# A change to a kernel

A Trainium2 kernel in Tile. Each change is traced through the code before it is run; then its result is given, and at the end why.

## The reference

~~~python
import math
import jax, jax.numpy as jnp
from jax import lax
import numpy as np
D_MODEL = 2048
BATCH = 1
SEQ = 256
DEPTH = 1
N_HEADS = 16
QK_NOPE_DIM = 128
ROPE_DIM = 64
V_HEAD_DIM = 128
Q_LORA_RANK = 512
KV_LORA_RANK = 512
MLA_WIDTH = N_HEADS * V_HEAD_DIM
CONV_WIDTH = D_MODEL
CONV_K = 3
ROPE_THETA = 10000.0
RMS_EPS = 1e-6
BLOCK_Q = 128
IN_SPLIT = [
    Q_LORA_RANK,
    KV_LORA_RANK,
    ROPE_DIM,
    MLA_WIDTH,
    CONV_WIDTH,
    CONV_WIDTH,
    CONV_WIDTH,
    CONV_WIDTH,
    D_MODEL,
    D_MODEL,
]
IN_TOTAL = sum(IN_SPLIT)
kernel_name = "hybrid_mla_shortconv_gated_merge"
def _rmsnorm(x, g):
    xf = x.astype(jnp.float32)
    r = lax.rsqrt(jnp.mean(xf * xf, axis=-1, keepdims=True) + RMS_EPS)
    return (xf * r * g.astype(jnp.float32)).astype(x.dtype)
def _rope_tables(positions):
    inv_freq = ROPE_THETA ** (-jnp.arange(0, ROPE_DIM, 2, dtype=jnp.float32) / ROPE_DIM)
    ang = positions.astype(jnp.float32)[..., None] * inv_freq
    return jnp.cos(ang), jnp.sin(ang)
def _apply_rope(x, cos, sin):
    xf = x.astype(jnp.float32)
    x1, x2 = jnp.split(xf, 2, axis=-1)
    out = jnp.concatenate([x1 * cos - x2 * sin, x1 * sin + x2 * cos], axis=-1)
    return out.astype(x.dtype)
def _causal_mla_attention(q_nope, q_rope, k_nope, k_rope, v):
    b, s, h, _ = q_nope.shape
    nb = s // BLOCK_Q
    scale = 1.0 / math.sqrt(QK_NOPE_DIM + ROPE_DIM)
    qn_blocks = q_nope.reshape(b, nb, BLOCK_Q, h, QK_NOPE_DIM).transpose(1, 0, 2, 3, 4)
    qr_blocks = q_rope.reshape(b, nb, BLOCK_Q, h, ROPE_DIM).transpose(1, 0, 2, 3, 4)
    key_pos = jnp.arange(s, dtype=jnp.int32)
    def one_block(args):
        qn, qr, blk = args
        sc = (jnp.einsum('bqhd,bkhd->bhqk', qn, k_nope)
              + jnp.einsum('bqhr,bkr->bhqk', qr, k_rope)).astype(jnp.float32) * scale
        q_pos = blk * BLOCK_Q + jnp.arange(BLOCK_Q, dtype=jnp.int32)
        mask = key_pos[None, :] <= q_pos[:, None]
        sc = jnp.where(mask[None, None], sc, -jnp.inf)
        p = jax.nn.softmax(sc, axis=-1).astype(v.dtype)
        return jnp.einsum('bhqk,bkhd->bqhd', p, v)
    out = lax.map(one_block, (qn_blocks, qr_blocks, jnp.arange(nb, dtype=jnp.int32)))
    return out.transpose(1, 0, 2, 3, 4).reshape(b, s, h, V_HEAD_DIM)
def setup_inputs(seed: int = 0) -> dict:
    key = jax.random.key(seed)
    ks = jax.random.split(key, 16)
    f32 = jnp.float32
    def w(k, shape, fan_in):
        return jax.random.normal(k, shape, f32) * (fan_in ** -0.5)
    def gain(k, n):
        return 1.0 + 0.02 * jax.random.normal(k, (n,), f32)
    x = jax.random.normal(ks[0], (BATCH, SEQ, D_MODEL), f32)
    start = jax.random.randint(ks[1], (BATCH, 1), 0, 1024, dtype=jnp.int32)
    positions = start + jnp.arange(SEQ, dtype=jnp.int32)[None, :]
    return {
        "x": x,
        "positions": positions,
        "pre_norm_g": gain(ks[2], D_MODEL),
        "w_in": w(ks[3], (D_MODEL, IN_TOTAL), D_MODEL),
        "q_a_norm_g": gain(ks[4], Q_LORA_RANK),
        "w_q_b": w(ks[5], (Q_LORA_RANK, N_HEADS * (QK_NOPE_DIM + ROPE_DIM)), Q_LORA_RANK),
        "kv_a_norm_g": gain(ks[6], KV_LORA_RANK),
        "w_kv_b": w(ks[7], (KV_LORA_RANK, N_HEADS * (QK_NOPE_DIM + V_HEAD_DIM)), KV_LORA_RANK),
        "conv_w": w(ks[8], (CONV_K, CONV_WIDTH), CONV_K),
        "w_o_mla": w(ks[9], (MLA_WIDTH, D_MODEL), MLA_WIDTH),
        "w_o_conv": w(ks[10], (CONV_WIDTH, D_MODEL), CONV_WIDTH),
        "w_out": w(ks[11], (D_MODEL, D_MODEL), D_MODEL),
        "post_norm_g": gain(ks[12], D_MODEL),
    }
def reference(x, positions, pre_norm_g, w_in, q_a_norm_g, w_q_b, kv_a_norm_g, w_kv_b,
              conv_w, w_o_mla, w_o_conv, w_out, post_norm_g):
    b, s, _ = x.shape
    cos, sin = _rope_tables(positions)
    for _layer in range(DEPTH):
        h = _rmsnorm(x, pre_norm_g)
        proj = jnp.einsum('bsd,de->bse', h, w_in)
        cuts = [int(c) for c in np.cumsum(IN_SPLIT)[:-1]]
        (q_a, c_kv, k_rope, z_mla, c_in, b_gate, c_gate, z_conv,
         g_mla, g_conv) = jnp.split(proj, cuts, axis=-1)
        q = jnp.einsum('bsr,re->bse', _rmsnorm(q_a, q_a_norm_g), w_q_b)
        q = q.reshape(b, s, N_HEADS, QK_NOPE_DIM + ROPE_DIM)
        q_nope, q_rope = q[..., :QK_NOPE_DIM], q[..., QK_NOPE_DIM:]
        kv = jnp.einsum('bsr,re->bse', _rmsnorm(c_kv, kv_a_norm_g), w_kv_b)
        kv = kv.reshape(b, s, N_HEADS, QK_NOPE_DIM + V_HEAD_DIM)
        k_nope, v = kv[..., :QK_NOPE_DIM], kv[..., QK_NOPE_DIM:]
        q_rope = _apply_rope(q_rope, cos[:, :, None, :], sin[:, :, None, :])
        k_rope = _apply_rope(k_rope, cos, sin)
        attn = _causal_mla_attention(q_nope, q_rope, k_nope, k_rope, v)
        attn = attn.reshape(b, s, MLA_WIDTH) * jax.nn.silu(z_mla)
        y_mla = jnp.einsum('bse,ed->bsd', attn, w_o_mla)
        u = c_gate * c_in
        u_pad = jnp.pad(u, ((0, 0), (CONV_K - 1, 0), (0, 0)))
        conv = sum(conv_w[k] * u_pad[:, k:k + s] for k in range(CONV_K))
        y_conv = jnp.einsum('bse,ed->bsd', b_gate * conv * jax.nn.silu(z_conv), w_o_conv)
        merged = jax.nn.sigmoid(g_mla) * y_mla + jax.nn.sigmoid(g_conv) * y_conv
        out = jnp.einsum('bsd,de->bse', merged, w_out)
        x = x + _rmsnorm(out, post_norm_g)
    return x
_drawn_inputs = setup_inputs
def setup_inputs(seed=0):
    import zlib
    import numpy as np
    out = dict(_drawn_inputs(seed))
    spreads = {}
    factors = {'q_a_norm_g': 8.0, 'kv_a_norm_g': 8.0, 'post_norm_g': 4.103}
    for name, (base, spread) in spreads.items():
        noise = np.random.default_rng([zlib.crc32(name.encode()), seed]).standard_normal(out[name].shape)
        drawn = base * np.exp(spread * noise) if base else spread * noise
        out[name] = __import__('jax').numpy.asarray(drawn.astype(out[name].dtype))
    for name, factor in factors.items():
        out[name] = (out[name] * factor).astype(out[name].dtype)
    return out
~~~

## The kernel

This version passes the check below. Parts that the changes do not touch are left out, as marked.

~~~python
import math
from contextlib import ExitStack
import numpy as np
import concourse.bass as bass
import concourse.tile as tile
from concourse import mybir
from concourse._compat import with_exitstack
from concourse.masks import make_causal_mask, make_identity
F32 = mybir.dt.float32
F32R = mybir.dt.float32r
I32 = mybir.dt.int32
AF = mybir.ActivationFunctionType
ALU = mybir.AluOpType
PSUM = bass.MemoryType.PSUM
P = 128
S = 256
NT = S // P
D = 2048
KD = D // P
H = 16
DN = 128
DR = 64
DV = 128
R = 512
KR = R // P
HG = 2
NG = H // HG
HV = 4
NV = H // HV
EPS = 1e-6
SCALE = 1.0 / math.sqrt(DN + DR)
MASKED = -3e38
UNIT = 2048
LINE = 32
HALF = UNIT // 2
SQ = S // 4
XW = S + R
PV = {}
# ... lines 39 to 45 left out
PV_N = _at
def _two_pi():
    from fractions import Fraction
    return Fraction("6.28318530717958647692528676655900576839433879875021164195")
def _parts_exact(bits, n):
    from fractions import Fraction
    x = _two_pi()
    out = []
    for _ in range(n):
        e = math.frexp(float(x))[1]
        q = Fraction(2) ** (e - bits)
        c = (x / q).__floor__() * q
        out.append(float(c))
        x -= c
    return out
FINE = _parts_exact(9, 7)
COARSE = _parts_exact(16, 3)
_terms = [(2.0**29 * c, 0, c) for c in FINE] + [(2.0**14 * c, 1, c) for c in FINE]
TERMS = [(w, c) for m, w, c in sorted(_terms, reverse=True) if m > 2.0**-29]
@with_exitstack
def tile_layer(ctx: ExitStack, tc: tile.TileContext, xw, w0, xb, x, pos, pvec, post_g, wc, wz, wcv, wkr, wqk, wqr, wv, cwr, wsq, xf, out):
    nc = tc.nc
    def matmul(*a, **kw):
        return tc.keep_in_program_order(nc.tensor.matmul(*a, **kw))
    const = ctx.enter_context(tc.tile_pool(name="const", bufs=1))
    top = ctx.enter_context(tc.tile_pool(name="top", bufs=1, side="right"))
    ssq = top.tile([P, NT, LINE // 2], F32, name="ssq")
    part = top.tile([P, LINE], F32, name="part")[:, :NT]
    row_s = [top.tile([P, LINE], F32, name=f"fss{t}")[:, :1] for t in range(NT)]
    row_r = [top.tile([P, LINE], F32, name=f"frr{t}")[:, :1] for t in range(NT)]
    ident = top.tile([P, P], F32, name="ident")
    top.tile([P, 184 - P], F32, name="top_pad")
    wpool = ctx.enter_context(tc.tile_pool(name="wpool", bufs=1))
    psum = ctx.enter_context(tc.tile_pool(name="psum", bufs=1, space=PSUM))
    dram = ctx.enter_context(tc.tile_pool(name="dram", bufs=1, space=bass.MemoryType.DRAM))
    plan = []
    def add(ap, width=UNIT):
        plan.append((ap, width))
        return len(plan) - 1
# ... lines 85 to 94 left out
    order = []
# ... lines 96 to 118 left out
    def load_raw(i):
        ap, w = plan[i]
        t = early.get(i)
        if t is None:
            t = wpool.tile([P, UNIT], F32, name=f"raw{i}", tag="raw", bufs=3)
# ... lines 124 to 140 left out
    def split_unit(i):
        t, w = raws.pop(i), plan[i][1]
        parts = []
        if i == u_kr:
            t = t[:, :w].rearrange("p (k c) -> p k c", k=KD)
            for h in range(2):
                both = wpool.tile([P, HALF], F32R, name=f"whi{i}_{h}", tag="whi", bufs=5)
# ... lines 148 to 153 left out
        if i <= u_qa[-1]:
            hi, lo = (wpool.tile([P, HALF], F32R, name=f"{o}{i}", tag=o, bufs=5) for o in ("whi", "wlo"))
# ... lines 156 to 162 left out
        for h in range(0, w, HALF):
            n = min(HALF, w - h)
            if u_out[3, 0] <= i < u_out[3, 3]:
                both = spool.tile([P, 2, HALF], F32R, name=f"whl{i}_{h}", tag=LAST[len(last_parts)], bufs=1)
                last_parts.append(both)
                hi, lo = both[:, 0, :], both[:, 1, :]
            else:
                hi = wpool.tile([P, HALF], F32R, name=f"whi{i}_{h}", tag="whi", bufs=5)
                lo = wpool.tile([P, HALF], F32R, name=f"wlo{i}_{h}", tag="wlo", bufs=5)
# ... lines 172 to 174 left out
    def ahead(i, raw=3, split=1):
        while done["raw"] < min(i + raw, done["end"]):
            load_raw(done["raw"])
            done["raw"] += 1
        while done["split"] < min(i + 1 + split, done["end"]):
            while done["raw"] <= done["split"]:
                load_raw(done["raw"])
                done["raw"] += 1
            split_unit(done["split"])
            done["split"] += 1
    def take(i):
        ahead(i)
        return pieces(splits.pop(i))
    def pieces(parts):
        def piece(j, n):
            o = j * n
            h, o = o // HALF, o % HALF
            return parts[h][0][:, o : o + n], parts[h][1][:, o : o + n]
        return piece
    def bank(name, tag="mm", bufs=4):
        return psum.tile([P, 512], F32, name=name, tag=tag, bufs=bufs)
    def product(ps, a, b, first, last, **kw):
        (ah, al), (bh, bl) = a, b
        matmul(ps, ah, bh, start=first, stop=False, **kw)
        matmul(ps, ah, bl, start=False, stop=False, **kw)
        matmul(ps, al, bh, start=False, stop=last, **kw)
    def products(items, **kw):
        for ps, (ah, al), (bh, _), first, _ in items:
            matmul(ps, ah, bh, start=first, stop=False, **kw)
            matmul(ps, al, bh, start=False, stop=False, **kw)
        for ps, (ah, _), (_, bl), _, last in items:
            matmul(ps, ah, bl, start=False, stop=last, **kw)
    def first_parts(blocks):
        for ps, w, both, first, _ in blocks:
            matmul(ps[:, :], w[0], both, start=first, stop=False)
    def second_parts(blocks):
        for ps, w, both, _, last in blocks:
            matmul(ps[:, :S], w[1], both[:, :S], start=False, stop=last)
    def split_act(hi, lo, src, keep=False, later=False):
        a = nc.scalar.activation(hi, src, AF.Copy)
        b = nc.vector.tensor_tensor(lo, src, hi.bitcast(F32), op=ALU.subtract)
        if keep:
            tc.keep_in_program_order(a)
        if keep or later:
            tc.keep_in_program_order(b)
    pv = const.tile([P, -(-PV_N // LINE) * LINE + S], F32, name="pv")
    nc.scalar.dma_start(out=pv[:, :], in_=pvec)
    x_first = pv[:, -(-PV_N // LINE) * LINE :]
    def col(name, k=0):
        o, _ = PV[name]
        return pv[:, o + k : o + k + 1]
    const.tile([P, P], F32, name="place")
    mhalf = const.tile([P, 1], F32, name="mhalf")
    nc.gpsimd.memset(mhalf[:, :], -0.5)
    hpi = const.tile([P, 1], F32, name="hpi")
    nc.gpsimd.memset(hpi[:, :], math.pi / 2)
    warm = const.tile([P, 1], F32, name="warm")
    nc.scalar.activation(warm[:, :], mhalf[:, :], AF.Sigmoid)
    idle = bank("idle", tag="st", bufs=1)
    one = nc.const_aps.tensor(1.0, [P, P], F32)
    for _ in range(8):
        matmul(idle[:, :P], one, one, start=True, stop=True)
    const.tile([P, LINE - 8 + 112 + P], F32, name="const_pad")
    cos_t = const.tile([P, S], F32, name="cos_t")
    sin_t = const.tile([P, S], F32, name="sin_t")
    r_x = const.tile([P, S], F32, name="r_x")
    r_both = const.tile([P, LINE], F32, name="r_both")
    nc.gpsimd.memset(r_both[:, :], 0.0)
    r_col, r_sq = r_both[:, :NT], r_both[:, NT : 2 * NT]
    main = ctx.enter_context(ExitStack())
    hp = main.enter_context(tc.tile_pool(name="hp", bufs=1, reuse_waits="tile"))
    def both_tile(n, i):
        return hp.tile([P, 4, 2 * S], F32R, name=f"{n}_both{i}", tag=f"both{i}", bufs=1)
    class Both:
        def __init__(self, n):
            self.tiles = [both_tile(n, i) for i in range(4)]
        def __getitem__(self, key):
            p, k, s = key
            return self.tiles[k // 4][p, k % 4, s]
    x_both = Both("x")
    fstack = ctx.enter_context(ExitStack())
    fp = fstack.enter_context(tc.tile_pool(name="fp", bufs=1, side="right"))
    at_f = fp.tile([P, H, S], F32, name="at_f")
    cv_f = fp.tile([P, KD, S], F32, name="cv_f")
    bstack = ctx.enter_context(ExitStack())
    bp = bstack.enter_context(tc.tile_pool(name="bp", bufs=1, side="right"))
    estack = main.enter_context(ExitStack())
    early_pool = estack.enter_context(tc.tile_pool(name="early_pool", bufs=1))
    lstack = ctx.enter_context(ExitStack())
    lp = lstack.enter_context(tc.tile_pool(name="lp", bufs=1, side="right"))
    qa = lp.tile([P, KR, 2 * S], F32R, name="qa")
    ckv = lp.tile([P, KR, 2 * S], F32R, name="ckv")
    kr = bp.tile([P, 2, S], F32R, name="kr")
    mask = bp.tile([P, 3 * P], F32, name="mask")
    nc.gpsimd.memset(mask[:, :], 0.0)
    for o in (0, 2 * P):
        make_causal_mask(nc, mask[:, o : o + P], mask_val=MASKED)
    lat_f = {n: at_f[:, 4 * i : 4 * i + 4, :].rearrange("p (t k) s -> p t (k s)", t=NT) for i, n in enumerate(("qa", "ckv"))}
    kr_f, kr_g = at_f[:, 8, :], at_f[:, 9, :]
# ... lines 274 to 277 left out
    def temp(name, shape=(P, S), dt=F32, bufs=2, tag=None):
        tag, n = tag or name.rstrip("0123456789_"), shape[-1]
        if n % LINE == 0:
            return bp.tile(list(shape), dt, name=name, tag=tag, bufs=bufs)
        return bp.tile([P, -(-n // LINE) * LINE], dt, name=name, tag=tag, bufs=bufs)[:, :n]
    def turned(src, via, n, far=None, queue=nc.gpsimd):
        via = via[:, : P * n]
        v = via.rearrange("p (q k x) -> p q k x", q=4, k=n)
        nc.vector.transpose(v.rearrange("p q k x -> p k q x"), src)
        if far is None:
            far = dram.tile([P, P * n], F32, name="far", tag=f"far{n}", bufs=4)[:, :]
        def go():
            f = far.rearrange("(q y) (i m) -> i y q m", q=4, i=4)
            for i in range(4):
                m = via[32 * i : 32 * i + 32, :].rearrange("y (q m) -> y q m", q=4)
                tc.keep_in_program_order(queue.dma_start(out=f[i], in_=m))
        def come(dst):
            tc.keep_in_program_order(queue.dma_start(out=dst, in_=far))
        return go, come
    def by_rows(t, n):
        return t.rearrange("p (i k x) -> p k i x", i=4, k=n)
    def quarters(t):
        return t.rearrange("p k (i x) -> p k i x", i=4)
    def split_scaled(dst, src, k):
        if k < 3:
            a = nc.vector.tensor_scalar(dst[:, k, :S], src, col("pre_g", k), None, op0=ALU.mult)
        else:
            a = nc.scalar.activation(dst[:, k, :S], src, AF.Copy, scale=col("pre_g", k))
        tc.keep_in_program_order(a)
        tc.keep_in_program_order(
            nc.vector.scalar_tensor_tensor(
                dst[:, k, S:], src, col("pre_g", k), dst[:, k, :S].bitcast(F32), op0=ALU.mult, op1=ALU.subtract
            )
        )
    def squares(name, chunks):
        ss = temp(f"ss_{name}", (P, NT), tag="rms_s")
        for t, (src, junk) in enumerate(chunks):
            a = nc.scalar.activation(junk, src, AF.Square, accum_out=ss[:, t : t + 1])
            if name == "x":
                tc.keep_in_program_order(a)
        return ss
    def inverse_root(r, v):
        tc.keep_in_program_order(
            nc.gpsimd.tensor_tensor(r, v, mhalf[:, :].to_broadcast([P, NT]), op=ALU.pow)
        )
    def input_norm():
# ... lines 324 to 331 left out
        far = dram.tile([NT, S // NT], F32, name="far_r")
# ... lines 333 to 340 left out
    def whole(dst, ps):
        t = temp("half")
        nc.scalar.activation(t[:, :], ps[:, S:], AF.Copy)
        nc.vector.tensor_tensor(dst, ps[:, :S], t[:, :], op=ALU.add)
    def rows(dst):
        tc.keep_in_program_order(nc.vector.tensor_tensor(dst, dst, r_x[:, :], op=ALU.mult))
    for n, shape, bufs in (("qn_hi", (P, HG, S), 1), ("qn_lo", (P, HG, S), 1), ("kn", (P, 2, HG, S), 1), ("qr", (P, HG, S), 2)):
# ... lines 348 to 352 left out
    def tables():
        pi = tables_pi
        y, n1, n2, r = (temp(f"ta_{n}", (P, SQ), bufs=1) for n in "ymnr")
        def scale(*a, **kw):
            tc.keep_in_program_order(nc.gpsimd.tensor_scalar(*a, **kw))
        def minus(*a):
            tc.keep_in_program_order(nc.gpsimd.tensor_tensor(*a, op=ALU.subtract))
        tc.keep_in_program_order(nc.gpsimd.tensor_copy(y[:, :], pi[:, :]))
        scale(r[:, :], y[:, :], col("freq"), None, op0=ALU.mult)
        def less(r, n, c):
            scale(y[:, :], n[:, :], c, None, op0=ALU.mult)
            minus(r[:, :], r[:, :], y[:, :])
# ... lines 365 to 383 left out
        def copied(dst, src):
            tc.keep_in_program_order(nc.gpsimd.tensor_copy(dst, src))
# ... lines 386 to 396 left out
        yield
    def rope(src, dst, keep=False):
        a, b = temp("rp_a", bufs=1), temp("rp_b", bufs=1)
        first = nc.vector.tensor_tensor(a[:, :], src, cos_t[:, :], op=ALU.mult)
        if keep:
            tc.keep_in_program_order(first)
        for q in range(4):
            i, o = slice(32 * q, 32 * q + 32), slice(32 * (q ^ 1), 32 * (q ^ 1) + 32)
            nc.vector.tensor_tensor(b[o, :], src[i, :], sin_t[i, :], op=ALU.mult)
        nc.vector.tensor_tensor(dst, a[:, :], b[:, :], op=ALU.add)
    def latent_products(pss, k, w, wk):
        cols = [x_both[:, k, o : o + P] for o in (0, P, S, S + P)]
        wh, wl_ = w(wk, R)
        for i, ws, first, last in ((0, wh, True, False), (2, wh, False, False), (0, wl_, False, True)):
            for t in range(NT):
                matmul(
                    pss[t][:, :], cols[i + t], ws, start=first and k == 0, stop=last and k == KD - 1
                )
    def latent_norm(name, pss, then=None):
# ... lines 416 to 424 left out
        far = dram.tile([P, NT * R], F32, name=f"far_{name}")
# ... lines 426 to 432 left out
    def latent_split(name, both, g):
        f = lat_f[name].rearrange("p t (i k x) -> p k t i x", i=4, k=KR)
        for k in range(KR):
            hi, lo = (both[:, k, o : o + S].rearrange("p (t i x) -> p t i x", t=NT, i=4) for o in (0, S))
            tc.keep_in_program_order(nc.scalar.activation(hi, f[:, k], AF.Copy, scale=col(g, k)))
            tc.keep_in_program_order(
                nc.vector.scalar_tensor_tensor(lo, f[:, k], col(g, k), hi.bitcast(F32), op0=ALU.mult, op1=ALU.subtract)
            )
# ... lines 441 to 472 left out
    def key_rope():
        rows(kr_f)
        rope(kr_f, kr_f, True)
        split_act(kr[:, 0, :], kr[:, 1, :], kr_f)
    def pair(name, shape, bufs=1):
        return [temp(f"{name}_{n}", shape, F32R, bufs, tag=f"{name}_{n}") for n in ("hi", "lo")]
# ... lines 479 to 486 left out
        def rest():
            second_parts(blocks)
            for ps in pss:
                f = temp("f")
                whole(f[:, :], ps)
                yield f
# ... lines 493 to 509 left out
    def group_r(g):
        kw = {} if g else {"tag": "cv", "bufs": 2}
        rest = narrow([f"qr{g}"], take(u_grp["r", g]), 0, qa, **kw)
        yield
        qr = temp("qr", (P, HG, S), F32R)
        (f,) = rest()
        rope(f[:, :], f[:, :])
        for j in range(HG):
            own, other = (slice(DR * i, DR * i + DR) for i in (j, 1 - j))
            split_act(qr[own, j, :], qr[other, j, :], f[own, :], g == 0)
        groups["r", g] = qr
    def group_v(v):
        vv = pair("vv", (P, NT, HV * DV))
        w = take(u_grp["v", v])
        for t in range(NT):
            ps = bank(f"vv{v}_{t}", **({"tag": "cv", "bufs": 2} if v else {}))
            for k in range(KR):
                c = [ckv[:, k, o + t * P : o + (t + 1) * P] for o in (0, S)]
                product(ps[:, :], c, w(k, HV * DV), k == 0, k == KR - 1)
            split_act(vv[0][:, t, :], vv[1][:, t, :], ps[:, :], v == 0)
        groups["v", v] = vv
        yield
    def make(i, j, *more):
        return {"a": group_a, "r": group_r, "v": group_v}[i](j, *more)
    def finish_all(*steps):
        for g in steps:
            for _ in g:
                pass
# ... lines 538 to 581 left out
        go, come = turned(p[:, :], temp("via", (P, 3 * P), bufs=1), 3)
        go()
        return p, lambda: come(p[:, :])
    def turn(p):
        pt = temp("pt", (P, 2, 3 * P), F32R, 1)
        hi, lo = (pt[:, j : j + 1, :].rearrange("p o (k q) -> p (o k) q", k=3) for j in range(2))
        split_act(quarters(hi), quarters(lo), by_rows(p[:, :], 3), True)
        return pt
# ... lines 590 to 611 left out
    far_at, far_cv, far_m = (
        [dram.tile([P, NT * 512], F32, name=f"far_{n}{g}") for g in range(4)] for n in ("at", "cv", "m")
    )
    z_ps = {}
    def quarter(pss, w, i):
        for t in range(NT):
            for k4 in range(4):
                k = 4 * i + k4
                a = [x_both[:, k, o + t * P : o + (t + 1) * P] for o in (0, S)]
                product(pss[t][:, :], a, w(k4, 512), k == 0, k == KD - 1)
    def gates(v, i):
        if i == 0:
            z_ps["now"] = [bank(f"z{v}_{t}") for t in range(NT)]
        quarter(z_ps["now"], take(u_gate[v][i]), i)
    def gates_done(v):
        for t in range(NT):
            ps, g, r = z_ps["now"][t], at_t[:, v, t, :], r_col[:, t : t + 1]
            nc.scalar.activation(g, ps[:, :], AF.Sigmoid, scale=r)
            now = nc.vector.scalar_tensor_tensor(g, ps[:, :], r, g, op0=ALU.mult, op1=ALU.mult)
            if v == 0:
                tc.keep_in_program_order(now)
    def gates_turn(v, t):
        g = at_t[:, v, t, :]
        go, come = turned(g, temp("cw", (P, 512), bufs=2), 4)
        go()
        return lambda: come(g)
# ... lines 638 to 668 left out
    def channels_join(j, t):
        u, w = cv_t[:, j, t, :], cv_w[:, t, :]
        nc.vector.tensor_tensor(u, u, w, op=ALU.mult)
        via = temp("cw", (P, 512), bufs=2) if t else temp("mv2", (P, 512), bufs=1, tag="mv2x")
        go, _ = turned(u, via, 4, far_cv[j][:, 512 * t : 512 * (t + 1)])
        go()
        return lambda: None
    def taps(j, t):
        u, parts = cv_t[:, j, t, :], []
        def bring(dst, src):
            tc.keep_in_program_order(nc.gpsimd.dma_start(out=dst, in_=src))
        for d in (1, 2):
            m = temp(f"mv{d}", (P, 512), bufs=1, tag=f"mv{d}x")
            if t:
                bring(m[:d, :], cv_t[P - d :, j, 0, :])
            else:
                tc.keep_in_program_order(nc.gpsimd.memset(m[:d, :], 0.0))
            bring(m[d:, :], u[: P - d, :])
            parts.append(m[:, :])
        def tap(d):
            cw = temp("cw", (P, 512), bufs=2)
            bring(cw[:, :], cwr[2 - d : 3 - d, 512 * j : 512 * (j + 1)].to_broadcast([P, 512]))
            return cw
        def join(dst, a, b, op):
            tc.keep_in_program_order(nc.vector.tensor_tensor(dst, a, b, op=op))
# ... lines 694 to 703 left out
    cv_w = bp.tile([P, NT, 512], F32, name="cv_w")
    KH = KD // 2
    FORMS = ("11", "5", "6", "7", "22", "3", "12")
    far_form = {n: dram.tile([P, KH * 2 * P], F32, name=f"far_form{n}") for n in FORMS}
    def make_forms():
        kq = 2
        area = early_pool.tile([P, 2, kq, S], F32, name="x_area")
        sums_4 = [early_pool.tile([P, kq, P], F32, name=f"form_sum{i}") for i in range(4)]
        for c in range(KH // kq):
            for i in range(2):
                tc.keep_in_program_order(
                    nc.sync.dma_start(
                        out=area[:, i], in_=xf[i][:, c * kq * S : (c + 1) * kq * S].rearrange("p (k s) -> p k s", k=kq)
                    )
                )
            yield
            yield
            for i in range(2):
                for k in range(kq):
                    x = area[:, i, k, :]
                    nc.scalar.activation(x, x, AF.Copy, scale=col("pre_g", KH * i + kq * c + k))
            x = area[:, :, :, :].rearrange("p i k s -> p (i k) s")
            nc.vector.tensor_tensor(x, x, r_x[:, :].unsqueeze(1).to_broadcast([P, 2 * kq, S]), op=ALU.mult)
            yield
            a11, a21 = area[:, 0, :, :P], area[:, 0, :, P:]
            a12, a22 = area[:, 1, :, :P], area[:, 1, :, P:]
            u, w, f7, f3 = (f[:, :, :] for f in sums_4)
            def tt(o, a, b, op):
                nc.vector.tensor_tensor(o, a, b, op=op)
            def part(n, src, sign=1.0):
                f = early_pool.tile([P, kq, 2, P], F32R, name=f"form{n}_{c}", tag="form", bufs=2)
                hi, lo = f[:, :, 0, :], f[:, :, 1, :]
                nc.scalar.activation(hi, src, AF.Copy, scale=sign)
                if sign == 1.0:
                    nc.vector.tensor_tensor(lo, src, hi.bitcast(F32), op=ALU.subtract)
                else:
                    nc.vector.scalar_tensor_tensor(lo, src, sign, hi.bitcast(F32), op0=ALU.mult, op1=ALU.subtract)
                w = kq * 2 * P
                return lambda: tc.keep_in_program_order(
                    nc.sync.dma_start(
                        out=far_form[n][:, c * w : (c + 1) * w], in_=f[:, :, :, :].rearrange("p k j c -> p (k j c)").bitcast(F32)
                    )
                )
            todo = (
                ("11", a11, 1.0, None), ("22", a22, 1.0, None), ("12", a12, 1.0, (u, a22, a21, ALU.subtract)),
                ("5", u, 1.0, (w, u, a11, ALU.add)), ("6", w, -1.0, (f7, a11, a21, ALU.subtract)),
                ("7", f7, 1.0, (f3, w, a12, ALU.subtract)), ("3", f3, 1.0, None),
            )
            for n, src, sign, following in todo:
                go = part(n, src, sign)
                if following:
                    tt(*following)
                yield
                go()
        while True:
            yield
    form, sums = {}, {}
    def bring_form(n):
        tc.keep_in_program_order(
            nc.sync.dma_start(
                out=form[n][:, :, :, :].rearrange("p k j c -> p (k j c)").bitcast(F32), in_=far_form[n][:, :]
            )
        )
    form_steps = make_forms()
    tap, coming, ps_by_head = None, [], {}
    def arrive():
        coming.pop(0)()
    def score(h, later=False):
        made_here = scores(h)
        def rest():
            ps_by_head[h], come = made_here(later)
            coming.append(come)
        return rest if later else rest()
    def turned_unit(far, both, first, tag=None, queue=nc.sync):
        box = []
        def load():
            name = f"turned_{both.name}{first}"
            if tag:
                t = spool.tile([P, UNIT], F32, name=name, tag=tag, bufs=1)
            else:
                t = wpool.tile([P, UNIT], F32, name=name, tag="raw", bufs=3)
            for i, f in enumerate(far):
                tc.keep_in_program_order(queue.dma_start(out=t[:, i * 1024 : (i + 1) * 1024], in_=f[:, :]))
            box.append(t)
        def split(i):
            def go(keep=False):
                for t in range(NT):
                    o = i * 1024 + t * 512
                    split_turned(box[0][:, o : o + 512], both[first + i], t, keep)
            return go
        return [[load if i == 0 else None, split(i), None, None] for i in range(len(far))]
    def split_turned(src, both, t, keep=False):
        ts, lo = slice(t * P, (t + 1) * P), slice(t * P + S, (t + 1) * P + S)
        split_act(quarters(both[:, :, ts]), quarters(both[:, :, lo]), by_rows(src, 4), keep)
    class Late(list):
        def __init__(self, name, make):
            list.__init__(self, [None] * 4)
            self.name, self.make = name, make
        def __getitem__(self, i):
            if list.__getitem__(self, i) is None:
                self[i] = self.make(i)
            return list.__getitem__(self, i)
    at_b, cv_b = (Late(n, lambda i, n=n: both_tile(n, i)) for n in ("at", "cv"))
    at_u = [u for a, b in ((0, 2), (2, 3), (3, 4)) for u in turned_unit(far_at[a:b], at_b, a)]
    cv_u = [u for a, b in ((0, 2), (2, 4)) for u in turned_unit(far_cv[a:b], cv_b, a)]
    for h in range(H):
        v, at = divmod(h, HV)
        if h == H - 2:
            estack.close()
            lstack.close()
            fleft = main.enter_context(tc.tile_pool(name="fleft", bufs=1, reuse_waits="tile"))
            form["11"] = fleft.tile([P, KH, 2, P], F32R, name="form_11", tag="f11", bufs=1)
            for u in range(2):
                early[u_first[u]] = sums["rt", u] = fleft.tile([P, UNIT], F32, name=f"first_rt{u}", tag=f"rt{u}", bufs=1)
# ... lines 818 to 920 left out
    wides = right.enter_context(tc.tile_pool(name="wides", bufs=1, side="right", reuse_waits="tile"))
    spool = right.enter_context(tc.tile_pool(name="spool", bufs=1, side="right", reuse_waits="tile"))
    LAST = ("f5", "f6", "rb0", "rc0", "rc1", "rb1")
    last_parts = []
    def form_tile(pool, n):
        return pool.tile([P, KH, 2, P], F32R, name=f"form_{n}", tag=f"f{n}", bufs=1)
    def sum_tile(name, tag, u):
        pool = fleft if tag == "rt" else spool
        return pool.tile([P, UNIT], F32, name=name, tag=f"{tag}{u}", bufs=1)
    def first_sums(tag):
        for u in range(2):
            sums[tag, u] = sum_tile(f"first_{tag}{u}", tag, u)
# ... lines 933 to 935 left out
        form[n] = form_tile(spool, n)
    first_sums("rc")
    for n in ("6", "7", "22"):
        form[n] = form_tile(spool, n)
    def wide(name, tag, bufs=1):
        return wides.tile([P, 512], F32, name=name, tag=tag, bufs=bufs)
    kept = {}
    def keep(key, t):
        kept[key] = dram.tile([P, 512], F32, name="kept_" + "_".join(map(str, key)))
        tc.keep_in_program_order(nc.sync.dma_start(out=kept[key][:, :], in_=t[:, :]))
    def again(key, t):
        tc.keep_in_program_order(nc.gpsimd.dma_start(out=t[:, :], in_=kept[key][:, :]))
    seq, pending, now = [], {}, [0]
    def later(n, fn):
        pending.setdefault(now[0] + n, []).append(fn)
    def unit(load=None, split=None, mm=None, after=None):
        seq.append([load, split, mm, after])
    def plain(i, pss, both, kk, after=None):
        def load():
            if done["raw"] <= i:
                load_raw(i)
                done["raw"] += 1
        def split():
            if done["split"] <= i:
                split_unit(i)
                done["split"] += 1
            return pieces(splits.pop(i))
        def mm(w):
            if kk == 0:
                pss.extend(bank(f"sq{i}_{t}") for t in range(NT))
            products([
                (
                    pss[t][:, :], [both(k)[:, o + t * P : o + (t + 1) * P] for o in (0, S)], w(k - 4 * kk, 512),
                    k == 0, k == KD - 1,
                )
                for t in range(NT) for k in range(4 * kk, 4 * kk + 4)
            ])
        unit(load, split, mm, after)
    def block(c, n, both, afters, last):
        pss = []
        out = []
        for kk in range(4):
            plain(u_d[c][n][kk], pss, both, kk, (lambda: last(pss)) if kk == 3 else afters.get(kk))
            out.append(seq.pop())
        return out
    met = {}
    def meet(c, t, combine):
        met[c, t] = met.get((c, t), 0) + 1
        if met[c, t] == 2:
            combine(c, t)
    def branch_block(c, both, n, combine):
        sums_of[n, c] = []
        def last(pss):
            for t in range(NT):
                sums_of[n, c].append(pss[t])
                meet((n, c), t, combine)
        return block(c, n, lambda k: both[k // 4][:, k % 4, :], {}, last)
    def weigh(nc_, t):
        n, c = nc_
        g = gate_of[n, c, t]
        nc.vector.tensor_tensor(g[:, :], sums_of[n, c][t][:, :], g[:, :], op=ALU.mult)
        later(1, lambda: keep(("m", c, t), g))
    fetched, wanted = {}, []
    def fetch():
        if wanted:
            c, t = wanted.pop(0)
            fetched[c, t] = wide(f"m{c}_{t}", "y", 2)
            again(("m", c, t), fetched[c, t])
    def merge(nc_, t):
        n, c = nc_
        if (c, t) not in fetched:
            fetch()
        g, m = gate_of[n, c, t], fetched.pop((c, t))
        nc.vector.tensor_tensor(g[:, :], sums_of[n, c][t][:, :], g[:, :], op=ALU.mult)
        nc.vector.tensor_tensor(m[:, :], m[:, :], g[:, :], op=ALU.add)
        go, _ = turned(m[:, :], g[:, :], 4, far_m[c][:, 512 * t : 512 * (t + 1)], nc.sync)
        later(1, go)
        later(1, fetch)
    sums_of, gate_of = {}, {}
    def paired(i, n, c, combine):
        banks, raw, res = {}, {}, {}
        def load(b, k, tag):
            def go():
                t = sums.pop((tag, k % 2)) if (tag, k % 2) in sums else sum_tile(f"b{i}_{b}_{k}", tag, k % 2)
                tc.keep_in_program_order(nc.sync.dma_start(out=t[:, :], in_=wsq[n, c + b, k]))
                raw[b, k] = t
            return go
        def add_by_transfer(dst, b, k):
            tc.keep_in_program_order(nc.gpsimd.dma_start(out=dst[:, :], in_=wsq[n, c + b, k], accum_op=ALU.add))
        def split(name, u, src, plus, then):
            def go():
# ... lines 1027 to 1033 left out
                for h in range(2):
                    hi = wpool.tile([P, HALF], F32R, name=f"shi{i}_{name}{u}_{h}", tag="whi", bufs=5)
                    lo = wpool.tile([P, HALF], F32R, name=f"slo{i}_{name}{u}_{h}", tag="wlo", bufs=5)
# ... lines 1037 to 1040 left out
                return pieces(out)
            return go
        def mm(b, f, u, first, last):
            tag, bufs = {"X": ("st", 1), "Z": ("cv", 2), "Y": ("o", 1)}[b]
            def go(w):
                if first and u == 0:
                    banks[b] = bank(f"s{b}{i}", tag=tag, bufs=bufs)
                products(
                    [
                        (
                            banks[b][:, :], (form[f][:, k, 0, :], form[f][:, k, 1, :]), w(k - 4 * u, 512),
                            first and k == 0, k == KH - 1,
                        )
# ... lines 1054 to 1056 left out
                )
            return go
        def gate_tile(name):
            return wide(f"s{name}{i}", "abcd"[("abcd".index(name) - i) % 4])
        def copy(name, b):
            res[name] = gate_tile(name)
            tc.keep_in_program_order(nc.scalar.activation(res[name][:, :], banks[b][:, :], AF.Copy))
        def plus(name, b):
            nc.vector.tensor_tensor(res[name][:, :], res[name][:, :], banks[b][:, :], op=ALU.add)
        def gate(name, b, t, sign, src=None):
            g = res[name]
            nc.scalar.activation(g[:, :], (g if src is None else src)[:, :], AF.Sigmoid, scale=sign)
            gate_of[n + 2, c + b, t] = g
            meet((n + 2, c + b), t, combine)
        def done_c():
            copy("c", "X")
            later(1, lambda: plus("c", "Z"))
            later(2, lambda: gate("c", 1, 1, -1.0))
        def done_x():
            res["d"] = gate_tile("d")
            gate("d", 0, 1, 1.0, banks["X"])
        def done_z():
            plus("b", "Z")
            later(1, lambda: gate("b", 1, 0, -1.0))
        def done_y():
            plus("a", "Y")
            later(1, lambda: gate("a", 0, 0, 1.0))
        by_transfer = i % 2 == 1
        items = [
            ("Q1", (0, 0), None, None, "11", "X", True, False, lambda: copy("a", "X")),
            ("V5", (0, 0), (1, 0), (1, 1), "5", "Z", True, False, None),
            ("V6", (0, 0), (1, 2), (0, 0) if by_transfer else None, "6", "X", False, False, lambda: copy("b", "X")),
            ("V7", (1, 0), None, None, "7", "X", False, False, done_c),
            ("V3", (1, 2), None, None, "3", "Z", False, True, done_z),
            ("V4", (0, 0), None if by_transfer else (0, 2), None, "22", "X", False, True, done_x),
# ... lines 1092 to 1094 left out
        for name, (nb, k), p, then, f, b, first, last, after in items:
# ... lines 1096 to 1105 left out
    ORDER = ("Q1", "V5", "V6", "V7", "V3", "V4", "Q2")
    def interleave(s, after):
        for name in ORDER:
            seq.extend(s[name])
            seq.extend(after.get(name, []))
    make_identity(nc, ident[:, :])
    p = [branch_block(c, at_b, 2, weigh) for c in range(4)]
    v = [branch_block(c, cv_b, 3, merge) for c in range(4)]
    s0, s1, s2, s3 = (paired(i, *a) for i, a in enumerate(((0, 0, weigh), (0, 2, weigh), (1, 0, merge), (1, 2, merge))))
    M_TAGS = ("f7", "f3", "f22", "f12")
    m_b = Late("m", lambda i: spool.tile([P, 4, 2 * S], F32R, name=f"m_both{i}", tag=M_TAGS[i], bufs=1))
    m_load = [turned_unit(far_m[a:b], m_b, a, tag, nc.gpsimd) for a, b, tag in ((0, 2, "rc0"), (2, 3, "rc1"), (3, 4, "rb1"))]
    interleave(s0, {
        "Q1": p[0][:2], "V5": at_u[2:3] + p[0][2:3] + at_u[3:] + p[0][3:],
        "V6": p[1][:1], "V7": p[1][1:2], "V3": p[1][2:3], "V4": p[1][3:],
    })
    interleave(s1, {"Q1": p[2][:2], "V5": p[2][2:], "V7": p[3][:1], "V3": p[3][1:2], "V4": p[3][2:3], "Q2": p[3][3:]})
    interleave(s2, {
        "Q1": cv_u[:1] + v[0][:1] + cv_u[1:2] + v[0][1:2], "V5": cv_u[2:3] + v[0][2:3] + cv_u[3:] + v[0][3:], "V7": v[1][:1], "V3": v[1][1:2], "V4": v[1][2:3], "Q2": v[1][3:],
    })
    interleave(s3, {"Q1": v[2][:2], "V5": v[2][2:], "V7": v[3][:1], "V3": v[3][1:2]})
    seq.extend(v[3][2:])
    def also(u, fn):
        old = u[3]
        u[3] = lambda: (old and old(), fn())
    for u, m in ((s3["V7"][1], 0), (v[3][3], 1)):
        also(u, m_load[m][0][0])
    also(s3["V4"][0], m_load[0][0][1])
    also(s3["V4"][1], m_load[0][1][1])
    def first_fetches(order):
        wanted.extend(order)
        fetch()
        fetch()
    also(s2["V6"][1], lambda: first_fetches([(0, 1), (0, 0), (1, 0), (1, 1)]))
    also(s3["V6"][1], lambda: first_fetches([(2, 1), (2, 0)]))
    def last_fetches():
        area = spool.tile([P, UNIT], F32, name="m3_area", tag="f6", bufs=1)
        for t in range(NT):
            fetched[3, t] = area[:, 512 * t : 512 * (t + 1)]
            again(("m", 3, t), fetched[3, t])
    also(s3["V7"][1], last_fetches)
    done["end"] = len(plan)
    pos = {id(u): i for i, u in enumerate(seq)}
    at_split = lambda u: max(0, pos[id(u)] - 2)
    raw_units = [u for u in seq if u[0]]
    loads = []
    for i, u in enumerate(raw_units):
        loads.append((at_split(u), at_split(raw_units[i - 3]) + 1 if i > 2 else -1, u[0]))
    for i in range(len(raw_units), len(raw_units) + 3):
        loads.append((len(seq) + i, at_split(raw_units[i - 3]) + 1, lambda: (load_raw(done["raw"]), done.update(raw=done["raw"] + 1))))
    sets = (s0, s1, s2, s3)
    AHEAD = 8
    for i, q in enumerate(sets):
        for name, b, k, tag, freed in (
            ("Q1", 0, 0, "rt", "V4"), ("V5", 1, 0, "rb", "Q2"), ("V6", 1, 2, "rc", "V3"),
            ("Q2" if i % 2 else "V4", 0, 2, "rb", "V7"),
        ):
            for u in range(2):
                if i == 0 and name == "Q1":
                    continue
                need = at_split(q[name][u])
                by = q if freed == "V7" else sets[i - 1] if i else None
                free = max(at_split(by[freed][u]) + 1, need - AHEAD) if by else -1
                loads.append((min(need, at_split(q["V5"][1]) + 1) if free < 0 else need, free, q["load"](b, k + u, tag)))
    for name, n in (("V5", "5"), ("V6", "6"), ("V7", "7"), ("V3", "3"), ("V4", "22"), ("Q2", "12")):
        need = pos[id(s0[name][0])]
        loads.append((need - 1, need - AHEAD, lambda n=n: bring_form(n)))
    loads.sort(key=lambda l: (max(l[1], -1), l[0]))
    ns = 0
    ready = {}
    for j in range(-1, len(seq)):
        while loads and loads[0][1] <= j:
            loads.pop(0)[2]()
        if j < 0:
            continue
        while ns < min(j + 3, len(seq)):
            ready[ns] = seq[ns][1]()
            ns += 1
        now[0] = j
        while j + 3 - (done["split"] - u_out[0, 0]) > len(seq) and done["split"] < u_out[0, 0] + 2:
            split_unit(done["split"])
            done["split"] += 1
# ... lines 1188 to 1195 left out
        for fn in pending.pop(n):
            fn()
    for l in loads:
        l[2]()
    assert not pending
    assert not wanted and not fetched
    last_m = m_load[2][0]
    def out_products(pss, w, kk, ts=range(NT)):
        products([
            (
                pss[t][:, :], [m_b[kk][:, k4, o + t * P : o + (t + 1) * P] for o in (0, S)], w(k4, 512),
                kk == 0 and k4 == 0, kk == 3 and k4 == 3,
            )
            for t in ts for k4 in range(4)
        ])
    pss = [[bank(f"out{c}_{t}") for t in range(NT)] for c in range(2)]
    for i, (c, kk) in enumerate(out_order[:4]):
# ... lines 1213 to 1215 left out
        elif i == 2:
            m_load[1][0][1]()
        out_products(pss[c], w, kk)
    main.close()
    op = ctx.enter_context(tc.tile_pool(name="op", bufs=1))
    xr = op.tile([P, NT, D], F32, name="xr")
    og = op.tile([P, NT, D], F32, name="og")
    gb = op.tile([P, D], F32, name="gb")
    nc.scalar.dma_start(out=gb[:, :], in_=post_g.to_broadcast([P, D]))
    def out_block(c, t, ps):
        cs = slice(512 * c, 512 * c + 512)
        junk = op.tile([P, 512], F32, name=f"junk{c}_{t}", tag="junk", bufs=2)
        nc.scalar.activation(junk[:, :], ps[:, :], AF.Square, accum_out=ssq[:, t, c : c + 1])
        if c == 3 and t:
            return ps
        og_now = nc.vector.tensor_tensor(og[:, t, cs], ps[:, :], gb[:, cs], op=ALU.mult)
        if c == 3:
            tc.keep_in_program_order(og_now)
    last = []
    def row_norm(t):
        ss, rr = row_s[t], row_r[t]
        nc.scalar.activation(ss[:, :], ssq[:, t, 3:4], AF.Sqrt, scale=1.0 / D, bias=part[:, t : t + 1])
        tc.keep_in_program_order(nc.vector.reciprocal(rr[:, :], ss[:, :]))
        return rr
    def normed(t, a, b, rr):
        cs = slice(a, b)
        r = nc.vector.scalar_tensor_tensor(
            og[:, t, cs], og[:, t, cs], rr[:, 0:1], xr[:, t, cs], op0=ALU.mult, op1=ALU.add
        )
        tc.keep_in_program_order(r)
    def store(t, a, b, src):
        tc.keep_in_program_order(nc.sync.dma_start(out=out[t * P : (t + 1) * P, a:b], in_=src))
    def finish(t):
        rr = row_norm(t)
        for a, b in ((0, 256), (256, 512), (512, 1024), (1024, 1536), (1536, 2048)):
            normed(t, a, b, rr)
            store(t, a, b, og[:, t, a:b])
    def finish_by_two(t, ps):
# ... lines 1254 to 1258 left out
        dg = op.tile([P, P], F32, name="dg")
        tc.keep_in_program_order(nc.scalar.activation(dg[:, :], ident[:, :], AF.Copy, scale=rr[:, 0:1]))
        o = op.tile([P, 512], F32, name="o_fin")
# ... lines 1262 to 1295 left out
def _cols(w):
    k, n = w.shape
    return np.ascontiguousarray(
        w.reshape(k // P, P, n // P, P).transpose(2, 1, 0, 3)
    ).reshape(n // P, P, k)
def _feat(v):
    return v.reshape(-1, P).T
def kernel(x, positions, pre_norm_g, w_in, q_a_norm_g, w_q_b, kv_a_norm_g, w_kv_b,
# ... lines 1304 to 1317 left out
    def grouped(w):
        w = _cols(np.ascontiguousarray(w).reshape(R, -1)).reshape(NG, -1, P, R)
        return np.ascontiguousarray(w.transpose(0, 2, 1, 3)).reshape(NG, P, -1)
# ... lines 1321 to 1325 left out
    cols = {
        "pre_g": _feat(arr(pre_norm_g)), "q_g": _feat(arr(q_a_norm_g)), "kv_g": _feat(arr(kv_a_norm_g)),
        "freq": np.tile(freq, 4)[:, None],
# ... lines 1329 to 1360 left out
    for name, a in arrays.items():
        ins[f"{name}_dram"] = a
        args.append(
            nc.dram_tensor(f"{name}_dram", a.shape, mybir.dt.from_np(a.dtype), kind="ExternalInput").ap()
        )
    args.append(nc.dram_tensor("out_dram", (S, D), F32, kind="ExternalOutput").ap())
# ... lines 1367 to 1371 left out
~~~

## The check

Each version is built for the chip and then run in the instruction-level simulator with its race detector on. The run must end, and the outputs must be finite and agree with the reference within bounds. A version can fail by a data race, a semaphore race, a deadlock, NaN or inf, wrong values, a read of memory that it has not written, or a refusal by the build. The simulator fills memory that was never written with NaN and refuses most reads of bytes that still belong to an earlier tile. Tile gives a tile its slot at its first write; tiles of one tag take their slots in the order in which the code first writes them, while other ready work may be reordered; a deadlock over slots is found when the kernel is built.

## Change 1, to the kernel above

~~~diff
--- before.py
+++ after.py
@@ -235,8 +235,6 @@
     for _ in range(8):
         matmul(idle[:, :P], one, one, start=True, stop=True)
     const.tile([P, LINE - 8 + 112 + P], F32, name="const_pad")
-    cos_t = const.tile([P, S], F32, name="cos_t")
-    sin_t = const.tile([P, S], F32, name="sin_t")
     r_x = const.tile([P, S], F32, name="r_x")
     r_both = const.tile([P, LINE], F32, name="r_both")
     nc.gpsimd.memset(r_both[:, :], 0.0)
@@ -264,6 +262,8 @@
     lp = lstack.enter_context(tc.tile_pool(name="lp", bufs=1, side="right"))
     qa = lp.tile([P, KR, 2 * S], F32R, name="qa")
     ckv = lp.tile([P, KR, 2 * S], F32R, name="ckv")
+    cos_t = bp.tile([P, S], F32, name="cos_t")
+    sin_t = bp.tile([P, S], F32, name="sin_t")
     kr = bp.tile([P, 2, S], F32R, name="kr")
     mask = bp.tile([P, 3 * P], F32, name="mask")
     nc.gpsimd.memset(mask[:, :], 0.0)
@@ -708,7 +708,7 @@
     def make_forms():
         kq = 2
         area = early_pool.tile([P, 2, kq, S], F32, name="x_area")
-        sums_4 = [early_pool.tile([P, kq, P], F32, name=f"form_sum{i}") for i in range(4)]
+        sums_2 = [early_pool.tile([P, kq, P], F32, name=f"form_sum{i}") for i in range(2)]
         for c in range(KH // kq):
             for i in range(2):
                 tc.keep_in_program_order(
@@ -727,11 +727,11 @@
             yield
             a11, a21 = area[:, 0, :, :P], area[:, 0, :, P:]
             a12, a22 = area[:, 1, :, :P], area[:, 1, :, P:]
-            u, w, f7, f3 = (f[:, :, :] for f in sums_4)
+            u, w = (f[:, :, :] for f in sums_2)
             def tt(o, a, b, op):
                 nc.vector.tensor_tensor(o, a, b, op=op)
             def part(n, src, sign=1.0):
-                f = early_pool.tile([P, kq, 2, P], F32R, name=f"form{n}_{c}", tag="form", bufs=2)
+                f = early_pool.tile([P, kq, 2, P], F32R, name=f"form{n}_{c}", tag="form", bufs=3)
                 hi, lo = f[:, :, 0, :], f[:, :, 1, :]
                 nc.scalar.activation(hi, src, AF.Copy, scale=sign)
                 if sign == 1.0:
@@ -746,8 +746,8 @@
                 )
             todo = (
                 ("11", a11, 1.0, None), ("22", a22, 1.0, None), ("12", a12, 1.0, (u, a22, a21, ALU.subtract)),
-                ("5", u, 1.0, (w, u, a11, ALU.add)), ("6", w, -1.0, (f7, a11, a21, ALU.subtract)),
-                ("7", f7, 1.0, (f3, w, a12, ALU.subtract)), ("3", f3, 1.0, None),
+                ("5", u, 1.0, (w, u, a11, ALU.add)), ("6", w, -1.0, (u, a11, a21, ALU.subtract)),
+                ("7", u, 1.0, (w, w, a12, ALU.subtract)), ("3", w, 1.0, None),
             )
             for n, src, sign, following in todo:
                 go = part(n, src, sign)
@@ -994,12 +994,12 @@
         n, c = nc_
         g = gate_of[n, c, t]
         nc.vector.tensor_tensor(g[:, :], sums_of[n, c][t][:, :], g[:, :], op=ALU.mult)
-        later(1, lambda: keep(("m", c, t), g))
+        later(4, lambda: keep(("m", c, t), g))
     fetched, wanted = {}, []
     def fetch():
         if wanted:
             c, t = wanted.pop(0)
-            fetched[c, t] = wide(f"m{c}_{t}", "y", 2)
+            fetched[c, t] = wide(f"m{c}_{t}", "y", 3)
             again(("m", c, t), fetched[c, t])
     def merge(nc_, t):
         n, c = nc_
@@ -1008,8 +1008,8 @@
         g, m = gate_of[n, c, t], fetched.pop((c, t))
         nc.vector.tensor_tensor(g[:, :], sums_of[n, c][t][:, :], g[:, :], op=ALU.mult)
         nc.vector.tensor_tensor(m[:, :], m[:, :], g[:, :], op=ALU.add)
-        go, _ = turned(m[:, :], g[:, :], 4, far_m[c][:, 512 * t : 512 * (t + 1)], nc.sync)
-        later(1, go)
+        go, _ = turned(m[:, :], g[:, :], 4, far_m[c][:, 512 * t : 512 * (t + 1)], nc.gpsimd if c > 1 else nc.sync)
+        later(0 if c > 1 else 4, go)
         later(1, fetch)
     sums_of, gate_of = {}, {}
     def paired(i, n, c, combine):
@@ -1128,14 +1128,13 @@
     def also(u, fn):
         old = u[3]
         u[3] = lambda: (old and old(), fn())
-    for u, m in ((s3["V7"][1], 0), (v[3][3], 1)):
-        also(u, m_load[m][0][0])
+    also(s3["V7"][1], m_load[0][0][0])
     also(s3["V4"][0], m_load[0][0][1])
     also(s3["V4"][1], m_load[0][1][1])
     def first_fetches(order):
         wanted.extend(order)
-        fetch()
-        fetch()
+        for _ in range(min(3, len(order))):
+            fetch()
     also(s2["V6"][1], lambda: first_fetches([(0, 1), (0, 0), (1, 0), (1, 1)]))
     also(s3["V6"][1], lambda: first_fetches([(2, 1), (2, 0)]))
     def last_fetches():
@@ -1199,6 +1198,7 @@
         l[2]()
     assert not pending
     assert not wanted and not fetched
+    m_load[1][0][0]()
     last_m = m_load[2][0]
     def out_products(pss, w, kk, ts=range(NT)):
         products([
~~~

### Trace

1. The hunks in order.
 - `cos_t`, `sin_t` (1 KiB per partition each) go from left pool `const` to right pool `bp`.
 - `make_forms`: four 1 KiB sum tiles become two, `u` and `w`, and tag `form` (2 KiB per tile) goes from 2 to 3 buffers.
 - The `todo` table reuses `u` and `w` for what were `f7` and `f3`.
 - `weigh`: `keep` is deferred 4 units, not 1.
 - `fetch`: tag `y` goes from 2 to 3 buffers.
 - `merge`: `go` is deferred 4 units for c=0,1; for c=2,3 it is deferred 0 and moves to the gpsimd queue.
 - `m_load[1]`'s load moves from `v[3][3]`'s hook to after the asserts.
 - `first_fetches` makes up to three fetches.

2. Names and lifetime of `cos_t`, `sin_t`. Both are created after `bp` opens, and the printed lines between the old and new places do not use them. `rope` and `tables` are closures that run later. The writes in `tables` are partly left out, but the names are unchanged. The last printed user is `rope`, called by `key_rope` and `group_r`, which also takes its temporaries from `bp`, so `bp` is open then. Partition ranges are unchanged: `src[i, :]` and `sin_t[i, :]` still start in the same quadrant.

3. Space. During attention `const` falls by 2048 bytes and `bp` rises by 2048. `early_pool` loses 2 x 1024 and gains one form tile, 2 x 2 x 128 x 4 = 2048. Once `wides` is open it gains one `y` tile, 512 x 4 = 2048, against the 2048 that `const` gave up. Every phase that can be seen is neutral to the byte, whichever side the memory is on, since left and right pools grow towards each other.

4. Are the form values still right with two sums? Chunk c=0: after form "12", `u = a22 - a21`. "5" splits `u`, then `w = u + a11`. "6" splits `w` with sign -1, then `u = a11 - a21`; `u`'s old readers (ACT copy, DVE subtract in "5", and `w`'s add) are all traced earlier. "7" splits the new `u`, then `w = w - a12`, an in-place elementwise operation with output and input fully aligned; `w`'s readers in "6" came earlier. "3" splits `w`. These equal the old `f7` and `f3`. Tile sets the write-after-read waits between ACT and DVE. In c=1 to 3, `u` is rewritten after "7" of the previous chunk has been traced. Values agree.

5. Form buffers. Each part's `go()` is traced after the next `yield`, before the next `part(...)`, so a form tile's last reader always precedes any reuse. Three buffers only loosen this.

6. Unit positions in `seq`, two units per item.
 - s0: Q1 0-1, V6 10-11, V7 13-14, V3 16-17, V4 19-20, Q2 22-23; p0 ends at 9, p1 at 21.
 - s1: Q1 24-25, V6 32-33, V7 34-35, V3 37-38, V4 40-41, Q2 43-44; p2 ends at 31, p3 at 45.
 - s2: Q1 46-47, V6 58-59, V7 60-61, V3 63-64, V4 66-67, Q2 69-70; v0 ends at 57, v1 at 71.
 - s3: Q1 72-73, V6 80-81, V7 82-83, V3 85-86, V4 88-89, Q2 90-91; v3[2], v3[3] are 92, 93.

7. Does the delay of 4 let a gate tile be overwritten, or its tag be retaken, before its DMA is traced? That could be a slot deadlock, if the new tile waits on a read queued behind it. Tags rotate by `(index - i) % 4`, one buffer each.
 - s0: d is weighed at 20, kept at 24; s1's a takes tag d at 25. It clears by one unit.
 - s0: a gates at 23+1=24, kept at 28; tag a is retaken at 33. b and c are weighed at 21, kept at 25; retaken at 35 and 41.
 - s1: d is weighed at 41, kept at 45; s2's a takes tag c at 47. a, b, c are weighed at 45, kept at 49; retaken at 59, 61, 67.
 - s2: d merges at 67, `go` at 71; s3's a takes tag b at 73. a, b, c merge at 71, `go` at 75; retaken at 81, 83, 89.
 Every deferred read is traced before the retaking write, so 4 fits.

8. Fetches against keeps. `first_fetches` runs at 59 and the last keep is at 49, so every `kept` key exists. It fetches (0,1), (0,0), (1,0) into the three `y` slots. Merge (0,1) at 67 schedules a fetch at 68, so (1,1) takes the slot of (0,1), whose last reader was the transpose at 67. Merges (1,0), (1,1), (0,0) come at 71. The `min(3, len(order))` at 81 gives two fetches, (2,1) and (2,0), into slots finished at 71. c=3 uses `m3_area`. `wanted` and `fetched` end empty.

9. Can `later(0, go)` be lost? Lines of the step loop are left out. The printed `for fn in pending.pop(n):` stands at the depth of a body whose parent is at function level, so a final drain follows the loop; the old merges at 93 with `later(1, ...)` also needed it. Merge (2,0) comes from a pending gate at 92, and its key 92 may already have been popped; the leftover then goes to that drain. `assert not pending` sits after it. s3's gate tags have no later taker, so lateness harms nothing there.

10. Is `far_m` traced as written before it is read? `m_load[0][0][0]` runs at 83; the c=0,1 writes are traced at 71 and 75. `m_load[1][0][0]()` stands after the drain and the asserts, thus after both `far_m[2]` writes. Left at 93 it could have preceded them. Its split comes at `elif i == 2`, after the load, so `box[0]` exists. `m_load[2]` reads `far_m[3]` later, in partly hidden lines reached through `last_m`, set after this point.

11. Queue move. The Trainium skill's DMA page says that sharing a queue does not order a dependent DMA after an earlier write; completion must be waited on. Tile adds that wait for the `far_m` write and read. The via buffer is SBUF and the far tile is DRAM, with no cast, so a gpsimd DMA is legal. For its data, `go` waits only on a DVE transpose traced earlier, so that wait cannot block the gpsimd queue in a cycle.

12. The rc1 tag. `m_load[1]`'s tile still takes it after `V6` sums of s3 and before the `LAST` entry "rc1", which needs output units of c=3, produced in the later phase.

13. Weighing: no fault was found. The riskiest new access is s0's `keep` of d at unit 24 against the tag's retake at 25, closed by `done_x` running at V4[1]=20 and `copy("a", "X")` at Q1[1]=25. The remaining doubt is the hidden drain of `pending`. The forecast is that the version passes.

Verdict before the run: it passes the check (chance of passing: 83 in 100).

### Result

The version passed the check. It also gave the right result on a Trainium2 chip.

## Why change 1 passed

A near version produced NaN or inf:

~~~text
NonfiniteError: far_m2_650 has 65536 nan elements, 50%
~~~

From that version to this one:

~~~diff
--- before.py
+++ after.py
@@ -1009,6 +1009,6 @@
         nc.vector.tensor_tensor(g[:, :], sums_of[n, c][t][:, :], g[:, :], op=ALU.mult)
         nc.vector.tensor_tensor(m[:, :], m[:, :], g[:, :], op=ALU.add)
-        go, _ = turned(m[:, :], g[:, :], 4, far_m[c][:, 512 * t : 512 * (t + 1)], nc.gpsimd if c == 3 else nc.sync)
-        later(0 if c == 3 else 4 if c < 2 else 3, go)
+        go, _ = turned(m[:, :], g[:, :], 4, far_m[c][:, 512 * t : 512 * (t + 1)], nc.gpsimd if c > 1 else nc.sync)
+        later(0 if c > 1 else 4, go)
         later(1, fetch)
     sums_of, gate_of = {}, {}
@@ -1129,6 +1129,5 @@
         old = u[3]
         u[3] = lambda: (old and old(), fn())
-    for u, m in ((s3["V7"][1], 0), (v[3][3], 1)):
-        also(u, m_load[m][0][0])
+    also(s3["V7"][1], m_load[0][0][0])
     also(s3["V4"][0], m_load[0][0][1])
     also(s3["V4"][1], m_load[0][1][1])
@@ -1200,4 +1199,5 @@
     assert not pending
     assert not wanted and not fetched
+    m_load[1][0][0]()
     last_m = m_load[2][0]
     def out_products(pss, w, kk, ts=range(NT)):
~~~

The easiest place to break is the order in which `far_m[2]` is written and loaded. Tile builds dependencies from accesses in the order the code traces them, so a load traced before a write gets no wait on it. That rule is Tile's; the message shows its effect.

`far_m[2]` holds 128 x 1024 elements, one half per `t`. In the s3 set, `done_x` merges (2,1) at unit 89. `done_y` runs at 91 and defers `gate("a", 0, 0, 1.0)` to 92, where (2,0) merges.

The near version used `later(... 3, go)` for c=2. The t=1 write was therefore traced at 92, but the t=0 write was due at 95, after the last unit, 93. Its load hung on `v[3][3]`, unit 93, so it read 128 x 512 = 65536 unwritten elements: exactly the reported "65536 nan elements, 50%".

Here `later(0 if c > 1 else 4, go)` may leave the write for the final drain, since key 92 may already be popped. Either way `m_load[1][0][0]()` stands after that drain and after `assert not pending`, so both writes are traced first. In the starting kernel `later(1, go)` made the t=0 write due at 93 itself; the lines ordering it against that hook are left out.

The trace in hindsight. The forecast was right. Step 10 decided it: the load after the drain follows both `far_m[2]` writes, and "Left at 93 it could have preceded them" is the near version's failure, there for the t=0 half. Recounting steps 6 to 8 gives the same units, down to s0's d kept at 24 against tag d retaken at 25. Step 13 named that margin as riskiest; the near failure points to `far_m[2]` instead. Step 9 inferred the drain from indentation, and step 12 leaned on left-out unit order. The pass settles the drain of `pending`, the space and the tag order for this build.

To carry over. When a deferred DRAM write is delayed, compute the unit at which its latest half is traced, including chained deferrals and the final drain, and check that the load of that buffer is traced after it.
